# Reworked last accumulation of the merge stage: explicit TensorE order for the final rows, the sample rows, the norm transposes and the first up-projection

A Trainium2 kernel in Tile, reviewed for correctness before it was run.

## The reference

~~~python
import jax, jax.numpy as jnp
from jax import lax
import numpy as np
D_MODEL = 1024
BATCH = 1
SEQ = 1024
DEPTH = 1
DEC_BATCH = 1
DEC_SEQ = 32
PAST_LEN = 512
CHUNK = 64
Q_BLOCK = 128
H_A = 8
NOPE = 64
ROPE = 32
DV = 64
Q_RANK = 384
KV_RANK = 256
ROPE_BASE = 10000.0
H_B = 8
D_HB = 64
D_FF = 2816
CONV_W = 3
EPS = 1e-6
NEG = -1e30
MLA_SCALE = (NOPE + ROPE) ** -0.5
SB_SCALE = D_HB ** -0.5
IN_SPLITS = [int(v) for v in np.cumsum([Q_RANK, KV_RANK, ROPE, H_B * D_HB, H_B * D_HB, H_B * D_HB, D_MODEL])]
N_IN = Q_RANK + KV_RANK + ROPE + 3 * H_B * D_HB + 2 * D_MODEL
kernel_name = "mla_stickbreaking_gated_hybrid_streaming_step"
def rms_norm(x, g):
    xf = x.astype(jnp.float32)
    y = xf * lax.rsqrt(jnp.mean(xf * xf, axis=-1, keepdims=True) + EPS)
    return (y * g.astype(jnp.float32)).astype(x.dtype)
def rope_tables(pos, dtype):
    inv = ROPE_BASE ** (-jnp.arange(0, ROPE, 2, dtype=jnp.float32) / ROPE)
    ang = pos.astype(jnp.float32)[:, None] * inv[None, :]
    return jnp.cos(ang).astype(dtype), jnp.sin(ang).astype(dtype)
def apply_rope(x, cos, sin):
    x1, x2 = x[..., :ROPE // 2], x[..., ROPE // 2:]
    return jnp.concatenate([x1 * cos - x2 * sin, x2 * cos + x1 * sin], axis=-1)
def mixer_inputs(h, pos, w_in, g_q_lat, w_uq, g_kv_lat):
    B, T, _ = h.shape
    p = h @ w_in
    q_lat, c_kv, k_r, q_b, k_b, v_b, g_a, g_b = jnp.split(p, IN_SPLITS, axis=-1)
    q = (rms_norm(q_lat, g_q_lat) @ w_uq).reshape(B, T, H_A, NOPE + ROPE)
    cos, sin = rope_tables(pos, h.dtype)
    q_nope = q[..., :NOPE]
    q_rope = apply_rope(q[..., NOPE:], cos[:, None, :], sin[:, None, :])
    k_rope = apply_rope(k_r, cos, sin)
    c_kv = rms_norm(c_kv, g_kv_lat)
    shp = (B, T, H_B, D_HB)
    return (q_nope, q_rope, c_kv, k_rope, q_b.reshape(shp), k_b.reshape(shp), v_b.reshape(shp),
            jax.nn.sigmoid(g_a), jax.nn.sigmoid(g_b))
def expand_latent(c_kv, w_uk, w_uv):
    B, S, _ = c_kv.shape
    return (c_kv @ w_uk).reshape(B, S, H_A, NOPE), (c_kv @ w_uv).reshape(B, S, H_A, DV)
def mla_attend(q_nope, q_rope, qpos, k_nope, k_rope, v, kpos):
    s = (jnp.einsum('bqhd,bshd->bhqs', q_nope, k_nope)
         + jnp.einsum('bqhr,bsr->bhqs', q_rope, k_rope)).astype(jnp.float32) * MLA_SCALE
    mask = (kpos[None, :] // CHUNK) <= (qpos[:, None] // CHUNK)
    p = jax.nn.softmax(jnp.where(mask, s, NEG), axis=-1)
    return jnp.einsum('bhqs,bshd->bqhd', p.astype(v.dtype), v)
def sb_attend(q, qpos, k, v, kpos):
    z = jnp.einsum('bqhd,bshd->bhqs', q, k).astype(jnp.float32) * SB_SCALE
    mask = kpos[None, :] < qpos[:, None]
    sp = jnp.where(mask, jax.nn.softplus(z), 0.0)
    later = lax.cumsum(sp, axis=3, reverse=True) - sp
    a = jnp.where(mask, jnp.exp(jax.nn.log_sigmoid(z) - later), 0.0)
    return jnp.einsum('bhqs,bshd->bqhd', a.astype(v.dtype), v)
def sweep_query_blocks(attend, qs, qpos, kvs, kpos):
    B, T = qs[0].shape[:2]
    nb = T // Q_BLOCK
    qs_b = tuple(jnp.moveaxis(q.reshape((B, nb, Q_BLOCK) + q.shape[2:]), 1, 0) for q in qs)
    qpos_b = qpos.reshape(nb, Q_BLOCK)
    def body(args):
        return attend(*args[:-1], args[-1], *kvs, kpos)
    out = lax.map(body, qs_b + (qpos_b,))
    return jnp.moveaxis(out, 0, 1).reshape((B, T) + out.shape[3:])
def conv_ffn(h, conv_state, w_up, conv_w, conv_b, w_down):
    T = h.shape[1]
    u = h @ w_up
    u_ext = jnp.concatenate([conv_state, u], axis=1)
    y = conv_b
    for i in range(CONV_W):
        y = y + conv_w[i] * u_ext[:, i:i + T]
    a, b = jnp.split(y, 2, axis=-1)
    return (jax.nn.gelu(a, approximate=True) * b) @ w_down, u_ext[:, T:]
def encoder_layer(x, c, pos, past, w_ada, b_ada, g_pre_mix, g_post_mix, g_pre_ffn, g_post_ffn,
                  w_in, g_q_lat, w_uq, g_kv_lat, w_uk, w_uv, w_proj_a, w_proj_b, w_out,
                  w_up, conv_w, conv_b, w_down):
    B, T, _ = x.shape
    ada = jax.nn.silu(c) @ w_ada + b_ada
    sh1, sc1, gt1, sh2, sc2, gt2 = [a[:, None, :] for a in jnp.split(ada, 6, axis=-1)]
    h = rms_norm(x, g_pre_mix) * (1 + sc1) + sh1
    q_nope, q_rope, c_kv, k_rope, q_b, k_b, v_b, g_a, g_b = mixer_inputs(h, pos, w_in, g_q_lat, w_uq, g_kv_lat)
    if past is None:
        k_nope, v_a = expand_latent(c_kv, w_uk, w_uv)
        o_a = sweep_query_blocks(mla_attend, (q_nope, q_rope), pos, (k_nope, k_rope, v_a), pos)
        o_b = sweep_query_blocks(sb_attend, (q_b,), pos, (k_b, v_b), pos)
        conv_state = jnp.zeros((B, CONV_W - 1, 2 * D_FF), x.dtype)
    else:
        past_ckv, past_krope, past_k, past_v, conv_state = past
        kpos = jnp.arange(past_ckv.shape[1] + T, dtype=jnp.int32)
        k_nope, v_a = expand_latent(jnp.concatenate([past_ckv, c_kv], axis=1), w_uk, w_uv)
        o_a = mla_attend(q_nope, q_rope, pos, k_nope, jnp.concatenate([past_krope, k_rope], axis=1), v_a, kpos)
        o_b = sb_attend(q_b, pos, jnp.concatenate([past_k, k_b], axis=1),
                        jnp.concatenate([past_v, v_b], axis=1), kpos)
    merged = (g_a * (o_a.reshape(B, T, H_A * DV) @ w_proj_a)
              + g_b * (o_b.reshape(B, T, H_B * D_HB) @ w_proj_b))
    x = x + gt1 * rms_norm(merged @ w_out, g_post_mix)
    h2 = rms_norm(x, g_pre_ffn) * (1 + sc2) + sh2
    f, new_conv = conv_ffn(h2, conv_state, w_up, conv_w, conv_b, w_down)
    x = x + gt2 * rms_norm(f, g_post_ffn)
    return x, (c_kv, k_rope, k_b, v_b, new_conv)
def setup_inputs(seed: int = 0) -> dict:
    key = jax.random.key(seed)
    ks = iter(jax.random.split(key, 40))
    nrm = lambda shape, s=1.0: jax.random.normal(next(ks), shape, jnp.float32) * s
    gain = lambda n: 1.0 + nrm((DEPTH, n), 0.05)
    L = DEPTH
    return {
        "x_prompt": nrm((BATCH, SEQ, D_MODEL)),
        "x_sample": nrm((DEC_BATCH, DEC_SEQ, D_MODEL)),
        "cache_mla_ckv": nrm((L, DEC_BATCH, PAST_LEN, KV_RANK)),
        "cache_mla_krope": nrm((L, DEC_BATCH, PAST_LEN, ROPE)),
        "cache_sb_k": nrm((L, DEC_BATCH, PAST_LEN, H_B, D_HB)),
        "cache_sb_v": nrm((L, DEC_BATCH, PAST_LEN, H_B, D_HB)),
        "state_ffn_conv": nrm((L, DEC_BATCH, CONV_W - 1, 2 * D_FF)),
        "c_prompt": nrm((BATCH, D_MODEL)),
        "c_sample": nrm((DEC_BATCH, D_MODEL)),
        "w_ada": nrm((L, D_MODEL, 6 * D_MODEL), D_MODEL ** -0.5),
        "b_ada": nrm((L, 6 * D_MODEL), 0.01),
        "g_pre_mix": gain(D_MODEL),
        "g_post_mix": gain(D_MODEL),
        "g_pre_ffn": gain(D_MODEL),
        "g_post_ffn": gain(D_MODEL),
        "w_in": nrm((L, D_MODEL, N_IN), D_MODEL ** -0.5),
        "g_q_lat": gain(Q_RANK),
        "w_uq": nrm((L, Q_RANK, H_A * (NOPE + ROPE)), Q_RANK ** -0.5),
        "g_kv_lat": gain(KV_RANK),
        "w_uk": nrm((L, KV_RANK, H_A * NOPE), KV_RANK ** -0.5),
        "w_uv": nrm((L, KV_RANK, H_A * DV), KV_RANK ** -0.5),
        "w_proj_a": nrm((L, H_A * DV, D_MODEL), (H_A * DV) ** -0.5),
        "w_proj_b": nrm((L, H_B * D_HB, D_MODEL), (H_B * D_HB) ** -0.5),
        "w_out": nrm((L, D_MODEL, D_MODEL), D_MODEL ** -0.5),
        "w_up": nrm((L, D_MODEL, 2 * D_FF), D_MODEL ** -0.5),
        "conv_w": nrm((L, CONV_W, 2 * D_FF), CONV_W ** -0.5),
        "conv_b": nrm((L, 2 * D_FF), 0.01),
        "w_down": nrm((L, D_FF, D_MODEL), D_FF ** -0.5),
    }
def reference(x_prompt, x_sample, cache_mla_ckv, cache_mla_krope, cache_sb_k, cache_sb_v, state_ffn_conv,
              c_prompt, c_sample, w_ada, b_ada, g_pre_mix, g_post_mix, g_pre_ffn, g_post_ffn,
              w_in, g_q_lat, w_uq, g_kv_lat, w_uk, w_uv, w_proj_a, w_proj_b, w_out,
              w_up, conv_w, conv_b, w_down):
    past_len = cache_mla_ckv.shape[2]
    pos_p = jnp.arange(x_prompt.shape[1], dtype=jnp.int32)
    pos_s = past_len + jnp.arange(x_sample.shape[1], dtype=jnp.int32)
    xp, xs = x_prompt, x_sample
    st_p = [[] for _ in range(5)]
    st_s = [[] for _ in range(5)]
    for l in range(DEPTH):
        w = (w_ada[l], b_ada[l], g_pre_mix[l], g_post_mix[l], g_pre_ffn[l], g_post_ffn[l],
             w_in[l], g_q_lat[l], w_uq[l], g_kv_lat[l], w_uk[l], w_uv[l], w_proj_a[l], w_proj_b[l], w_out[l],
             w_up[l], conv_w[l], conv_b[l], w_down[l])
        xp, sp = encoder_layer(xp, c_prompt, pos_p, None, *w)
        past = (cache_mla_ckv[l], cache_mla_krope[l], cache_sb_k[l], cache_sb_v[l], state_ffn_conv[l])
        xs, ss = encoder_layer(xs, c_sample, pos_s, past, *w)
        for i in range(5):
            st_p[i].append(sp[i])
            st_s[i].append(ss[i])
    p_ckv, p_kr, p_k, p_v, p_conv = [jnp.stack(a, axis=0) for a in st_p]
    s_ckv, s_kr, s_k, s_v, s_conv = [jnp.stack(a, axis=0) for a in st_s]
    return (xp, xs, p_ckv, p_kr, p_k, p_v, p_conv, s_ckv, s_kr, s_k, s_v, s_conv)
_drawn_inputs = setup_inputs
def setup_inputs(seed=0):
    import zlib
    import numpy as np
    out = dict(_drawn_inputs(seed))
    spreads = {}
    factors = {'cache_mla_krope': 2.693, 'b_ada': 3.413, 'g_q_lat': 8.0, 'conv_b': 8.0}
    for name, (base, spread) in spreads.items():
        noise = np.random.default_rng([zlib.crc32(name.encode()), seed]).standard_normal(out[name].shape)
        drawn = base * np.exp(spread * noise) if base else spread * noise
        out[name] = __import__('jax').numpy.asarray(drawn.astype(out[name].dtype))
    for name, factor in factors.items():
        out[name] = (out[name] * factor).astype(out[name].dtype)
    return out
~~~

## The kernel before

This version passed the check below.

Parts that the change does not touch are left out, as marked.

~~~python
import numpy as np
from contextlib import ExitStack
from itertools import chain
import concourse.bass as bass
import concourse.tile as tile
from concourse import mybir
F32 = mybir.dt.float32
F32R = mybir.dt.float32r
BF16 = mybir.dt.bfloat16
AF = mybir.ActivationFunctionType
ALU = mybir.AluOpType
AX = mybir.AxisListType
PSUM = bass.MemoryType.PSUM
DRAM = bass.MemoryType.DRAM
P = 128
D = 1024
KT = 8
TP = 1024
TS = 32
T = TP + TS
NB = 352
PAST = 512
KS = PAST + TS
NH = 8
FF = 2816
NCH = FF // P
EPS = 1e-6
NEG = -1e30
N_IN = 4256
BIG = 1056
NK = 2
UW = 1060
YW = 1058
HC = 528
UT = 1060
class K:
# ... lines 37 to 43 left out
    BUFS = {"A": 5, "Q": 3, "big": 3, "o": 2, "QZ": 1, "t": 5, "mh": 4, "ml": 4, "dh": 3, "dl": 3, "ada": 1, "G": 1, "Gs": 1, "xs": 1, "jk": 1, "s": 3, "pv": 1, "tr": 2, "mm": 2, "KSm": 1, "VSm": 1, "ObH": 1, "ObL": 1}
    def tl(self, pool, shape, dt=F32, tag=None):
        return pool.tile(shape, dt, tag=tag, name=self.nm(tag or "t"), bufs=self.BUFS.get(tag))
# ... lines 47 to 50 left out
    def lo(self, out, full, hi):
        return self.nc.vector.tensor_tensor(out, full, hi.bitcast(F32), ALU.subtract)
    def mm3(self, ps, lh, ll, rh, rl, start, stop):
        m = self.nc.tensor.matmul
        m(ps, lh, rh, start=start, stop=False)
# ... lines 56 to 63 left out
    def wsplit(self, raw, n=1024):
# ... lines 65 to 68 left out
        return h, l
    def rstd(self, ss, n, rows):
        nc = self.nc
        v = self.tl(self.sm, [P, 1], F32, "rv")
# ... lines 73 to 75 left out
        return r
    def sumsq(self, src, rows, pool, tag, width=1024):
        junk = self.tl(pool, [P, width], F32, tag)
        junk = (junk.bitcast(BF16) if width == 512 else junk)[:, : src.shape[-1]]
# ... lines 80 to 82 left out
    def consts(self):
        nc, a = self.nc, self.a
        nc.scalar.preload_act_table_set("natural_log_exp_and_others")
        c = self.cp = self.ctx.enter_context(self.tc.tile_pool(name="const", bufs=1))
        self.sm = self.ctx.enter_context(self.tc.tile_pool(name="small", bufs=4))
        self.ps = self.ctx.enter_context(self.tc.tile_pool(name="ps", bufs=2, space=PSUM))
        self.dr = self.ctx.enter_context(self.tc.tile_pool(name="scratch", bufs=1, space=DRAM))
        self.W = self.ctx.enter_context(self.tc.tile_pool(name="w", bufs=2))
        def ct(shape, dt=F32, name="c"):
            return c.tile(shape, dt, name=self.nm(name))
# ... lines 93 to 130 left out
    def ada_prep(self, tp):
# ... lines 132 to 147 left out
        self.cT = self.cp.tile([P, 8, 32], F32, name="cT")
        nc.vector.memset(self.cT, 0.0)
        nc.vector.tensor_copy(self.cT[:, :, 0:2], ps[:, 0:16].rearrange("p (j k) -> p k j", j=2))
        self.gtd = self.dr.tile([2, 2, D], F32, name="gtd")
        self.ada_todo = [(v, k) for v in range(2, 6) for k in range(KT)]
    def ada_step(self, n, pool, tp):
        nc, a = self.nc, self.a
        ps = self.bank("mm")
# ... lines 156 to 173 left out
    def ada_turn(self):
        nc, v = self.nc, self.ada_sum
        self.ada_sum = None
        if v is not None:
# ... lines 178 to 186 left out
            if v in (2, 5):
                for j in range(4):
                    nc.gpsimd.dma_start(self.gtd[v // 3, :, j * 256 : j * 256 + 256], self.acc[32 * j : 32 * j + 2])
    def gain(self, out, v, g0, k0=0, n=8):
        k = slice(k0, k0 + n)
        self.nc.vector.scalar_tensor_tensor(
            out[:, k], self.adaT[:, v, k], 1.0, self.gvT[:, g0 + k0 : g0 + k0 + n].unsqueeze(2).broadcast_to([P, n, 2]),
            ALU.add, ALU.mult)
    def ada_half(self, hf, wp, tp):
        nc, a = self.nc, self.a
        acc = self.tl(tp, [P, 256], F32, f"ada{hf}")
# ... lines 198 to 215 left out
        self.gain(self.g1, 1, 0, 4 * hf, 4)
    def norm_T(self, t0, xs, g, sv, tp, k0=0, k1=KT):
        nc = self.nc
        if t0 < 8:
# ... lines 220 to 239 left out
        else:
# ... lines 241 to 250 left out
            self.lo(l, f, h)
    def quarters(self, dst, src, eng=None):
        for j in range(4):
            c = slice(j * 256, j * 256 + 256)
            if dst.shape[0] == P:
                (eng or self.nc.sync).dma_start(dst[32 * j : 32 * j + 32], src[:, c])
            else:
                eng.dma_start(dst[:, c], src[32 * j : 32 * j + 32])
    def rstd_s(self, f, tp):
        nc = self.nc
        junk = self.tl(tp, [P, 512], F32, "hf")[:, :256]
# ... lines 262 to 268 left out
    def new_H(self):
        self.Hp = self.tc.alloc_tile_pool(name=self.nm("H"), bufs=1, side="right", reuse_waits="tile")
        self.Hht = self.Hp.tile([P, KT, T], F32R, name=self.nm("hh"))
        self.Hlt = self.Hp.tile([P, KT, T], F32R, name=self.nm("hl"))
        self.Hh = [self.Hht[:, k] for k in range(KT)]
        self.Hl = [self.Hlt[:, k] for k in range(KT)]
    def stage_h(self):
# ... lines 276 to 278 left out
        with self.tc.tile_pool(name="st_h", bufs=2, reuse_waits="tile") as tp, self.tc.tile_pool(name="wada", bufs=8, reuse_waits="tile") as wp:
# ... lines 280 to 309 left out
            norm(8, 1)
    def mtile(self, wh, wl, xh, xl, blocks, nk, tags="mm"):
        tags = tags.split()
        for i, (c0, n) in enumerate(blocks):
# ... lines 314 to 318 left out
    BLK = ((0, NB), (NB, NB), (2 * NB, NB))
# ... lines 320 to 335 left out
    def sb_pair(self, p):
# ... lines 337 to 366 left out
        def ev_out(name, after=None):
            def ev(tr, t0, n, r):
                st = self.tl(self.Sp, [P, n * P], F32, "nat" if n > 1 else "nat1")
                nc.scalar.copy(st[:r, : n * P], tr[:r, : n * P])
# ... lines 371 to 380 left out
        V = self.tl(self.Sp, [P, 8, 2, P], F32R, "V")
        vf = self.tl(self.At, [P, BIG], F32, "big")
        wh, wl = self.w_in_tile(v0)
        for c0, n, ps in self.mtile(wh, wl, self.Hh, self.Hl, self.BLK, KT):
            nc.scalar.copy(vf[:, c0 : c0 + n], ps[:, :n])
        def vsplit(st, tr, t0, n, r):
            if t0 < 8:
                sv = st.rearrange("r (j h d) -> r j h d", j=4, h=2)
# ... lines 389 to 394 left out
        def score(h, ps, i, c0, n, last):
            q = slice(i * P, (i + 1) * P)
            Q, KH, KL = (Qe, KHe, KLe) if h == 0 else (Qo, KHo, KLo)
# ... lines 398 to 409 left out
    ORDER = """
# ... lines 411 to 443 left out
    def sb_piece(self, A, ps, c0, n, seen):
# ... lines 445 to 458 left out
        return first
    def turn(self, u, jb, at):
        nc = self.nc
        tr = self.bank("tr")
# ... lines 463 to 493 left out
    def sb_weights(self, pieces, w):
        nc = self.nc
        A = self.tl(self.At, [P, TP], F32, "A")
# ... lines 497 to 512 left out
    def mla_weights(self, pieces, w):
        nc = self.nc
        B = self.tl(self.At, [P, TP], F32, "A")
# ... lines 516 to 584 left out
    def ptrans_sample(self, B):
        nc = self.nc
        PT = self.tl(self.At, [P, TP], F32, "A")
# ... lines 588 to 606 left out
    def sb_sample(self, b):
        nc, a = self.nc, self.a
        os = self.osb
        QZ = self.tl(self.sm2, [P, 4, 64], F32, "QZ")
# ... lines 611 to 640 left out
        B = self.sb_weights(pieces[::-1], KS)
        PT = self.ptrans_sample(B)
# ... lines 643 to 668 left out
    def att_pools(self):
        nc = self.nc
        self.sm2 = self.At = self.tc.alloc_tile_pool(name="att", bufs=2, reuse_waits="tile")
# ... lines 672 to 674 left out
        for i in range(1):
            h = self.At.tile([P, 512], F32R, name=self.nm("ptd"), bufs=1)
            l = self.At.tile([P, 512], F32R, name=self.nm("ptd"), bufs=1)
# ... lines 678 to 681 left out
        self.qt = self.At.tile([P, T], F32, name="qt", bufs=1)
        nc.sync.dma_start(self.qt, self.a["k_ropeq"])
        self.obd, self.oad = ([self.dr.tile([P, T], F32, name=f"{n}{k}") for k in range(4)] for n in ("ob", "oa"))
        self.gd = self.dr.tile([16, P, T], F32, name="gd")
        self.pbd = self.dr.tile([8, P, T], F32, name="pbd")
        self.x1d = self.dr.tile([8, P, D], F32, name="x1d")
        self.x1s = self.dr.tile([P, 256], F32, name="x1s")
    def stage_sb(self):
        nc = self.nc
        S = self.Sp = self.tc.alloc_tile_pool(name="sb", bufs=2, reuse_waits="tile")
        self.qsb = S.tile([P, 4, TS], F32, name="qsb", bufs=1)
        self.ksb = S.tile([P, 4, TS], F32, name="ksb", bufs=1)
        self.vsb = S.tile([TS, 512], F32, name="vsb", bufs=1)
        self.osb = S.tile([P, 4, TS], F32, name="osb", bufs=1)
        self.KLz = [S.tile([P, TP], F32R, name=self.nm("KLz"), bufs=1) for _ in range(2)]
# ... lines 697 to 728 left out
    def stage_lat(self):
        nc, a = self.nc, self.a
        L = self.Lp = self.tc.alloc_tile_pool(name="lat", bufs=1, reuse_waits="tile")
        t1 = lambda w, dt=F32R: L.tile([P, w], dt, name=self.nm("lat"))
# ... lines 733 to 739 left out
        self.QZm = L.tile([P, 4, 64], F32, name="QZm")
        self.QRm = L.tile([P, 8, TS], F32, name="QRm")
        lp = self.tc.alloc_tile_pool(name="lt", bufs=2, reuse_waits="tile")
# ... lines 743 to 780 left out
        KR = self.KR
# ... lines 782 to 831 left out
    def stage_mla(self):
        nc, a = self.nc, self.a
        O = self.Op = self.tc.alloc_tile_pool(name="mlo", bufs=2, side="right", reuse_waits="tile")
        M = self.tc.alloc_tile_pool(name="mla", bufs=2, side="right", reuse_waits="tile")
        qt = self.qt
        QZ, QR = self.QZm, self.QRm
        nc.vector.memset(QZ, 0.0)
        K0 = [O.tile([P, T], F32R, name=self.nm(n), bufs=1) for n in ("KH", "KL")]
        KHs, KLs = ([x[:, :TP], M.tile([P, TP], F32R, name=self.nm(n), bufs=1)] for x, n in zip(K0, ("KH", "KL")))
        Vs = None
        for p in range(4):
# ... lines 843 to 846 left out
            h = self.tl(self.W, [P, 1024], F32R, "wh")
            l = self.tl(self.W, [P, 1024], F32R, "wl")
            rq = raw[:, 0:576].rearrange("p (k h c) -> p k h c", k=3, h=2)
            hq, lq = (x[:, 0:768].rearrange("p (k h c) -> p k h c", k=3, h=2) for x in (h, l))
# ... lines 851 to 857 left out
            KH, KL = ([x[(2 * p + e) % NK] for e in range(2)] for x in (KHs, KLs))
            gt = "mm" if p else "mm s s"
            QH, QL = [], []
            def values():
# ... lines 862 to 867 left out
                for t in range(0, 8, 2):
                    ps = self.bank(gt.split()[t // 2 % len(gt.split())])
                    for j in range(2):
                        tk = slice((t + j) * P, (t + j + 1) * P)
                        for k in range(2):
                            self.mm3(ps[:, j * 256 : j * 256 + 256], self.CPh[k][:, tk], self.CPl[k][:, tk],
                                     h[:, k * 256 : k * 256 + 256], l[:, k * 256 : k * 256 + 256], k == 0, k == 1)
                    pv = ps.rearrange("r (j q h d) -> r j q h d", j=2, q=2, h=2)
# ... lines 876 to 886 left out
            def queries():
                for e in range(2):
# ... lines 889 to 895 left out
                    nc.vector.tensor_copy(QR[64:128, 2 * p + e], qf[64:128, TP:T])
                    QH.append(qh)
                    QL.append(ql)
            if p == 0:
                Vs = values()
# ... lines 901 to 935 left out
            self.proj_b(p, M)
        q = lambda: [self.tl(O, [P, T], F32R, g) for g in ("QH", "QL")]
        q0, q1 = q(), q()
        self.xh, self.xl = zip(q1, q0, K0, o3)
        ks = (1, 2, 0)
        for k in ks:
            f = self.tl(self.At, [P, BIG], F32, "big")
            nc.sync.dma_start(f, self.oad[k])
# ... lines 944 to 948 left out
        self.w2 = raw[2]
        for m, tags in enumerate(("mm mm s", "s s")):
            h, l = self.split_proj(raw[m])
            self.pa.append((h, l, [self.bank(g) for g in tags.split()]))
            for ps, (c0, n) in zip(self.pa[m][2], self.BLK[::-1]):
                for k in ks:
                    self.mm3(ps[:, :n], h[:, k], l[:, k], self.xh[k][:, c0 : c0 + n], self.xl[k][:, c0 : c0 + n], k == 1, False)
        z = self.tl(self.sm, [P, 1], F32, "ss")
        with self.tc.issue_after(self.exp.ins):
            nc.scalar.activation(z, self.epsc, AF.Sigmoid)
        M.release()
# ... lines 960 to 978 left out
    def mla_sample_expand(self, b, M):
# ... lines 980 to 991 left out
        for t in range(5):
            r = P if t < 4 else TS
            tk = slice(t * P, t * P + r)
            ps = self.bank("mm")
            for k in range(2):
                self.mm3(ps[:r, :256], CSh[k][:, tk], CSl[k][:, tk], h[:, 1, k], l[:, 1, k], k == 0, k == 1)
            nc.scalar.copy(VSm[:r, t], ps[:r, :256])
        return KSm, VSm
    def mla_sample(self, b, M, QZ, QR, KSm, VSm):
        nc = self.nc
        if b == 0:
            self.osm = self.sm2.tile([P, 4, TS], F32, name=self.nm("os"), tag="os", bufs=1)
        pieces = []
        for j in range(2):
# ... lines 1006 to 1009 left out
            for pp in range(2):
                nc.tensor.matmul(ps[64 * pp : 64 * pp + 64, :272], QZ[:, 2 * b + pp], KSm[:, pp, c],
                                 start=False, stop=True, skip_group_check=True)
            pieces.append((ps, j * 272, 272))
        PT = self.ptrans_sample(self.mla_weights(pieces, KS))
        def vals(kt, pp):
# ... lines 1016 to 1029 left out
    def proj_b(self, i, M):
        nc, a = self.nc, self.a
        NQ = T // 4
# ... lines 1033 to 1035 left out
        for k in range(4):
            f = self.tl(self.At, [P, 512], F32, "nat")[:, :NQ]
            nc.sync.dma_start(f, self.obd[k][:, c0 : c0 + NQ])
            self.hi(oh[:, k], f)
            self.lo(ol[:, k], f, oh[:, k])
        for m in range(KT):
            raw = self.wload([(0, 512, a["w_proj_b"][0, :, m * P : m * P + P].rearrange("(k p) c -> p k c", p=P), 4)])
            h, l = (x[:, :512].rearrange("p (k c) -> p k c", k=4) for x in self.wsplit(raw, 512))
            for _, n, ps in self.mtile(h, l, [oh[:, k] for k in range(4)], [ol[:, k] for k in range(4)], ((0, NQ),), 4):
                g = self.tl(self.At, [P, 512], F32, "nat")
                nc.scalar.copy(g[:, :n], ps[:, :n])
                nc.gpsimd.dma_start(self.pbd[m, :, c0 : c0 + n], g[:, :n])
    def natural(self, facc, lhs, ws, first, done=None, tags="s"):
        nc = self.nc
        n = 0
        self.added = [None, None]
        for t in range(8):
            tk = slice(t * P, t * P + P)
            for h in range(2):
                hs = slice(h * 512, h * 512 + 512)
                ps = self.bank(tags.split()[n % len(tags.split())])
                n += 1
                for i, ((lh, ll), (wh, wl)) in enumerate(zip(lhs, ws)):
                    self.mm3(ps, lh[:, tk], ll[:, tk], wh[:, hs], wl[:, hs], i == 0, i == len(lhs) - 1)
                if first:
                    nc.scalar.copy(facc[t][:, hs], ps)
                else:
                    self.added[h] = nc.vector.tensor_tensor(facc[t][:, hs], facc[t][:, hs], ps, ALU.add).ins
            if done:
                done(t)
    def natural_s(self, facc, lhs, ws, first, done=None):
        nc = self.nc
        ps = self.bank("pv")
        mm = [(x, w) for x, wl in zip(lhs, ws) for w in wl]
        for i, (x, w) in enumerate(mm):
            for j in range(4):
                nc.tensor.matmul(ps[32 * j : 32 * j + 32, :256], x, w[:, j * 256 : j * 256 + 256],
                                 start=i == 0, stop=i == len(mm) - 1)
        if first:
            nc.scalar.copy(facc[8], ps[:, :256])
        else:
            nc.vector.tensor_tensor(facc[8], facc[8], ps[:, :256], ALU.add)
        if done:
            done(8)
    def new_facc(self, pool):
        return [pool.tile([P, D] if t < 8 else [P, 256], F32, name=self.nm("facc")) for t in range(9)]
    def dsplit(self, pool, raw, tags="dh dl"):
        h, l = (self.tl(pool, [P, D], F32R, g) for g in tags.split())
        self.hi(h, raw)
        self.lo(l, raw, h)
        return h, l
    def gate_rows(self, i, gname, G, Gs, tmp, tmps):
        nc, g = self.nc, self.a[gname][0]
        nc.sync.dma_start(G, self.gtd[i, 0].partition_broadcast(P))
        nc.sync.dma_start(tmp, g.partition_broadcast(P))
        nc.vector.tensor_tensor(G, G, tmp, ALU.mult)
        for j in range(4):
            r, c = slice(32 * j, 32 * j + 32), slice(256 * j, 256 * j + 256)
            nc.sync.dma_start(Gs[r], self.gtd[i, 1, c].partition_broadcast(32))
            nc.sync.dma_start(tmps[r], g[c].partition_broadcast(32))
        nc.vector.tensor_tensor(Gs, Gs, tmps, ALU.mult)
    def post(self, f, rs, G, x, eng=None):
        nc = self.nc
        nc.vector.scalar_tensor_tensor(f, f, rs, G, ALU.mult, ALU.mult)
        (eng or nc.vector).tensor_tensor(f, f, x, ALU.add)
    def stage_merge(self):
        nc, a = self.nc, self.a
        E = self.E = self.tc.alloc_tile_pool(name="acc", bufs=1, reuse_waits="tile")
        facc = self.facc = self.new_facc(E)
        E3 = self.E3 = self.tc.alloc_tile_pool(name="work", bufs=2, reuse_waits="tile")
        m0 = [self.tl(E3, [P, T], F32R, g) for g in ("mh", "ml")]
        xh, xl = self.xh, self.xl
        lhs, lhs_s, ws = [], [], []
        def nat(n, first=False, done=None):
            b = lambda x: x.bitcast(F32)
            self.natural_s(facc, lhs_s[:n], [(b(h), b(l)) for h, l in ws[:n]], first, done)
            self.natural(facc, lhs[:n], ws[:n], first, done)
            del lhs[:n], lhs_s[:n], ws[:n]
        for m in range(KT):
            mc = slice(m * P, (m + 1) * P)
            h, l, banks = self.pa.pop(0) if self.pa else (*self.split_proj(self.w_proj_a(m) if m > 2 else self.w2), [])
            gs = []
            for s in (0, 1):
                g = self.tl(E3, [P, UW], F32, "t")[:, :T]
                nc.sync.dma_start(g, self.gd[8 * s + m])
                nc.scalar.activation(g, g, AF.Sigmoid)
                gs.append(g)
            mh, ml = m0 if m == 0 else [self.tl(E3, [P, T], F32R, g) for g in ("mh", "ml")]
            ga, gb = gs
            pb = self.tl(E3, [P, UW], F32, "t")[:, :T]
            nc.sync.dma_start(pb, self.pbd[m])
            nc.vector.tensor_tensor(gb, gb, pb, ALU.mult)
            blks = self.BLK[::-1] if banks else self.BLK
            for (c0, n), ps in zip(blks, banks):
                self.mm3(ps[:, :n], h[:, 3], l[:, 3], xh[3][:, c0 : c0 + n], xl[3][:, c0 : c0 + n], False, True)
            banks = [(*b, ps) for b, ps in zip(blks, banks)]
            for c0, n, ps in chain(banks, self.mtile(h, l, xh, xl, blks[len(banks) :], 4, {1: "tr", 2: "tr mm mm"}.get(m, "mm tr"))):
                c = slice(c0, c0 + n)
                nc.vector.tensor_tensor(ga[:, c], ps[:, :n], ga[:, c], ALU.mult)
            nc.vector.tensor_tensor(ga, ga, gb, ALU.add)
            self.hi(mh, ga)
            self.lo(ml, ga, mh)
            ms = self.tl(E3, [P, TS], F32, "gs")
            nc.vector.tensor_copy(ms, ga[:, TP:T])
            lhs.append((mh, ml))
            lhs_s.append(ms)
            raw = self.tl(self.W, [P, D], F32, "wr")
            nc.sync.dma_start(raw, a["w_out"][0, mc])
            ws.append(self.dsplit(E3, raw, "dh dl" if m % 4 < 3 else "dr dr"))
            if m in (2, 4):
                nat(2, m == 2)
        self.Op.release()
        H = self.Hp = self.tc.alloc_tile_pool(name="h2", bufs=1, side="right", reuse_waits="tile")
        self.B1h, self.B1l, self.B2h, self.B2l = (H.tile([P, 4, HC], F32R, name=self.nm("B")) for _ in range(4))
        Fp = self.Fp = self.tc.alloc_tile_pool(name="h2f", bufs=1, side="right", reuse_waits="tile")
        self.f2 = Fp.tile([P, KT, HC], F32, name="f2")
        G = self.tl(E3, [P, UW], F32, "t")[:, :D]
        tmp = self.tl(E3, [P, UW], F32, "t")[:, :D]
        Gs = self.tl(E3, [P, 256], F32, "Gs")
        xs, tmps = (self.tl(E3, [P, 512], F32, g)[:, :256] for g in ("jk", "hf"))
        self.gate_rows(0, "g_post_mix", G, Gs, tmp, tmps)
        xn, rs = [], []
        def done(t):
            f = facc[t]
            if t == 8:
                self.quarters(xs, a["x_sample"][0])
                self.post(f, self.rstd_s(f, E3), Gs, xs)
                nc.gpsimd.dma_start(self.x1s, f)
                nc.vector.tensor_scalar(xs, f, self.rstd_s(f, E3), None, ALU.mult)
                self.norm_2(8, [xs], E3)
                return
            rs.append(self.rstd(self.sumsq(f, P, E3, "jk", 512), D, P))
            if t:
                with self.tc.issue_after(self.added[1]):
                    resid(t - 1)
            if t == 7:
                first = ((self.B1h, self.B1l), (self.B2h, self.B2l))
                self.first = [self.up_half(self.up_set[0], first, ("mm", "mm"))]
                resid(7)
                self.first.append(self.up_half(self.up_set[1], first, ("s", "s")))
        def resid(t):
            f = facc[t]
            x = self.tl(E3, [P, UW], F32, "t")[:, :D]
            nc.sync.dma_start(x, a["x_prompt"][0, t * P : (t + 1) * P])
            self.post(f, rs[t], G, x, None)
            nc.sync.dma_start(self.x1d[t], f)
            r = self.rstd(self.sumsq(f, P, E3, "jk", 512), D, P)
            if t < 6:
                self.hi(x, f, r)
            else:
                nc.vector.tensor_scalar(x, f, r, None, ALU.mult)
            xn.append(x)
            if t % 2:
                self.norm_2(t - 1, xn[-2:], E3)
        self.up_set = [self.wsplit(self.w_up(0)), self.wsplit(self.w_up(NCH))]
        nat(4, False, done)
        E3.release()
        E.release()
    def norm_2(self, t0, xs, tp):
        nc, g = self.nc, self.g2
        if t0 < 8:
            c = (t0 % 4) * P
            cs = slice(c, c + 256)
            for k in range(0, KT, 2):
                tr = self.bank("tr")
                f = self.tl(tp, [P, 512], F32, "hf").rearrange("p (k c) -> p k c", k=2) if t0 < 4 else self.f2[:, k : k + 2, cs]
                for e in range(2):
                    kc = slice((k + e) * P, (k + e) * P + P)
                    for j, x in enumerate(xs):
                        o = e * 256 + j * P
                        nc.tensor.transpose(tr[:, o : o + P], x[:, kc], self.idt)
                for e in range(2):
                    b, sc, x = self.adaT[:, 3, k + e, 0:1], g[:, k + e, 0:1], tr[:, e * 256 : e * 256 + 256]
                    if t0 == 6 and e:
                        nc.vector.tensor_scalar(f[:, e], x, sc, b, ALU.mult, ALU.add)
                    else:
                        nc.scalar.activation(f[:, e], x, AF.Identity, bias=b, scale=sc)
                if t0 < 4:
                    h, l = (x[:, k % 4 : k % 4 + 2, cs] for x in ((self.B1h, self.B1l) if k < 4 else (self.B2h, self.B2l)))
                    nc.vector.tensor_copy(h, f)
                    self.lo(l, f, h)
        else:
            tr = self.bank("tr")
            for c in range(2):
                nc.tensor.transpose(tr[:, c * P : c * P + P], xs[0][:, c * P : c * P + P], self.idt)
            f = self.tl(tp, [P, 512], F32, "hf")[:, :256].rearrange("p (k t) -> p k t", t=TS)
            for k in range(KT):
                j, c = k // 2, k % 2
                nc.scalar.activation(f[:, k], tr[:, c * P + 32 * j : c * P + 32 * j + 32],
                                     AF.Identity, bias=self.adaT[:, 3, k, 1:2], scale=g[:, k, 1:2])
            for k, h, l in ((0, self.B1h, self.B1l), (4, self.B2h, self.B2l)):
                x, h, l = f[:, k : k + 4, 0:16], h[:, :, 512:HC], l[:, :, 512:HC]
                nc.vector.tensor_copy(h, x)
# ... lines 1229 to 1235 left out
        return raw
    HB = ((0, 256), (256, 272))
    def part(self, s, i):
        return [x[:, 512 * i : 512 * i + 512].rearrange("p (k c) -> p k c", k=4) for x in s]
    def prod(self, ps, blk, w, x, first):
        m = self.nc.tensor.matmul
        c0, n = self.HB[blk]
        c = slice(c0, c0 + n)
        for k in range(4):
            m(ps[:, :n], w[0][:, k], x[0][:, k, c], start=first and k == 0, stop=False, skip_group_check=True)
            m(ps[:, :n], w[0][:, k], x[1][:, k, c], start=False, stop=False, skip_group_check=True)
            m(ps[:, :n], w[1][:, k], x[0][:, k, c], start=False, stop=k == 3, skip_group_check=True)
    def up_half(self, w, xs, tags):
        banks = [self.bank(g) for g in tags]
        for b, ps in enumerate(banks):
            for i, x in enumerate(xs):
                self.prod(ps, b, self.part(w, i), x, i == 0)
        return banks
    def up_first(self, xt, yt):
        A = self.up_set.pop(0)
        X, Y = [self.bank(xt) for _ in range(2)], [self.bank(g) for g in yt]
        for ps, i, x in ((X, 0, (self.B1h, self.B1l)), (Y, 1, (self.B2h, self.B2l))):
            for b in range(2):
                self.prod(ps[b], b, self.part(A, i), x, True)
        return X, Y
    def stage_up(self):
        nc, a = self.nc, self.a
        F = self.F = self.tc.alloc_tile_pool(name="ffn", bufs=1, reuse_waits="tile")
        FT = self.FT = self.tc.alloc_tile_pool(name="ffnt", bufs=1, reuse_waits="tile")
        f2, B1h, B1l, B2h, B2l = self.f2, self.B1h, self.B1l, self.B2h, self.B2l
        T4, B4, T2, T1, T3 = ([FT.tile([P, 4, HC], F32R, name=self.nm("T")) for _ in range(2)] for _ in range(5))
        bufs = {"u": 5, "S": 2, "q1": 1, "q2": 1, "q3": 1, "wh": 1, "wl": 1, "gs": 4}
        add = nc.vector.tensor_tensor
        def tl(shape, dt, tag):
            return F.tile(shape, dt, tag=tag, name=self.nm(tag), bufs=bufs[tag])
        self.ftl = tl
        self.B = ((B1h, B1l), (B2h, B2l), T2, T1, T3, T4, B4)
        self.gdn = self.dr.tile([NCH // 2, P, 7 * 512], F32, name="gdn")
        self.n_set = 2
        def split(raw, n=1024):
            self.n_set += 1
            if self.n_set % 3 == 0:
                h, l = (tl([P, 1024], F32R, g) for g in ("wh", "wl"))
                self.hi(h[:, :n], raw[:, :n])
                self.lo(l[:, :n], raw[:, :n], h[:, :n])
                return h, l
            return self.wsplit(raw, n)
        def where(half, blk):
            c0, n = self.HB[blk]
            m = min(n, 512 - c0)
            yield slice(0, m), slice(2 + 512 * half + c0, 2 + 512 * half + c0 + m)
            if m < n:
                yield slice(m, n), slice(1028 + 16 * half, 1044 + 16 * half)
        cs = [slice(c0, c0 + n) for c0, n in self.HB]
        ns = [n for _, n in self.HB]
        part, prod = self.part, self.prod
        def row(cc):
            u = tl([P, UT], F32, "u")
            nc.gpsimd.memset(u[:, 0:2], 0.0)
            nc.gpsimd.tensor_copy(u[:, 1026:1028], self.cvT[:, 4:6, cc])
            return u
        def up(ch):
            Z = [None] * 2
            def plus(u, half, b, ps, q):
                c0 = self.HB[b][0]
                for s, d in where(half, b):
                    add(u[:, d], ps[:, s], q[:, c0 + s.start : c0 + s.stop], ALU.add)
            ra = self.w_up(ch)
            self.up_set.append(split(ra))
            X, Y = self.up_first(("mm", "tr")[ch % 2], ("s", "s"))
            yield
            ua = row(ch)
            q1, q2 = (tl([P, HC], F32, g) for g in ("q1", "q2"))
            for b in range(2):
                nc.scalar.copy(q1[:, cs[b]], X[b][:, : ns[b]])
            for b in range(2):
                plus(ua, 0, b, Y[b], q1)
            yield
            rb = self.w_up(NCH + ch)
            S1 = tl([P, 1024], F32, "S")
            add(S1[:, 512:], rb[:, :512], rb[:, 512:], ALU.add)
            add(S1[:, :512], S1[:, 512:], ra[:, :512], ALU.subtract)
            A = split(S1)
            yield
            for b in range(2):
                prod(X[b], b, part(A, 0), self.B[2], False)
                nc.scalar.copy(q2[:, cs[b]], X[b][:, : ns[b]])
            for b in range(2):
                Z[b] = self.bank("s")
                prod(Z[b], b, part(A, 1), self.B[3], True)
            yield
            S2 = tl([P, 1024], F32, "S")
            add(S2[:, :512], ra[:, :512], rb[:, :512], ALU.subtract)
            add(S2[:, 512:], ra[:, 512:], S1[:, :512], ALU.subtract)
            A = split(S2)
            if ch % 2 == 0:
                tokens()
            q3 = tl([P, HC], F32, "q3")
            ub = row(NCH + ch)
            for b in range(2):
                prod(X[b], b, part(A, 0), self.B[4], False)
                nc.scalar.copy(q3[:, cs[b]], X[b][:, : ns[b]])
                plus(ub, 1, b, Z[b], q3)
            yield
            A4 = split(rb[:, 512:], 512)
            for b in range(2):
                prod(X[b], b, part(A4, 0), self.B[5], False)
                for s, d in where(0, b):
                    nc.scalar.copy(ub[:, d], X[b][:, s])
            yield
            for b in range(2):
                prod(Z[b], b, part(A, 1), self.B[6], False)
                plus(ua, 1, b, Z[b], q2)
            finish(ch, ua, ub)
        def finish(ch, ua, ub):
            ys = []
            for i, (u, cc) in enumerate(((ua, ch), (ub, NCH + ch))):
# ... lines 1353 to 1356 left out
                else:
                    y = self.Rp.tile([P, YW], F32, tag="ge", name=self.nm("ge"), bufs=1)
                nc.scalar.activation(y, u[:, 2:1060], AF.Identity, bias=self.cvT[:, 3, cc : cc + 1],
                                     scale=self.cvT[:, 2, cc : cc + 1])
                for w in (1, 0):
                    nc.vector.scalar_tensor_tensor(y, u[:, w : w + YW], self.cvT[:, w, cc : cc + 1], y,
                                                   ALU.mult, ALU.add)
                ys.append(y)
            ya, yb = ys
            nc.scalar.activation(ya, ya, AF.Gelu_apprx_tanh)
            nc.vector.tensor_tensor(ya, ya, yb, ALU.mult)
            gs = tl([P, TS], F32, "gs") if ch < NCH - 1 else self.Rp.tile([P, TS], F32, name=self.nm("gs"))
            nc.vector.tensor_copy(gs, ya[:, 1026:1058])
            self.gs.append((ch, gs))
            if ch % 2 == 0:
                self.ge = ya
# ... lines 1373 to 1389 left out
        b12, b22 = f2[:, 0:4], f2[:, 4:8]
        fl = lambda x: x.bitcast(F32)
        def both(d, c, x):
            self.hi(d[0][:, :, c], x)
# ... lines 1394 to 1404 left out
        def sums1():
            for c in blocks:
                x = b12[:, :, c]
                add(x, x, fl(B1h[:, :, c]), ALU.subtract)
                add(x, x, fl(B1l[:, :, c]), ALU.subtract)
                both(T1, c, x)
        def sums2():
# ... lines 1412 to 1415 left out
        def sums4():
            for c in blocks:
                x = b22[:, :, c]
                add(x, fl(B2h[:, :, c]), x, ALU.subtract)
                add(x, x, fl(B2l[:, :, c]), ALU.add)
                both(T4, c, x)
        def evac(u, half, banks):
            for b in range(2):
                for s, d in where(half, b):
                    nc.scalar.copy(u[:, d], banks[b][:, s])
        self.gs, self.pend = [], None
        B1, B12 = ((B1h, B1l), (B2h, B2l)), (T4, B4)
        ua, ub = row(0), row(NCH)
        evac(ua, 0, self.first[0])
        evac(ub, 0, self.first[1])
        wa, wb = self.up_set
        self.up_set = []
        va = split(self.w_up(1))
        split2()
        uc = row(1)
        evac(uc, 0, self.up_half(va, B1, ("s", "pv")))
        sums3()
        evac(ua, 1, self.up_half(wa, B12, ("tr", "tr")))
        vb = split(self.w_up(NCH + 1))
        sums1()
        evac(ub, 1, self.up_half(wb, B12, ("mm", "mm")))
        ud = row(NCH + 1)
        evac(ud, 0, self.up_half(vb, B1, ("s", "s")))
        sums2()
        evac(uc, 1, self.up_half(va, B12, ("s", "pv")))
        finish(0, ua, ub)
        evac(ud, 1, self.up_half(vb, B12, ("tr", "tr")))
        u2 = up(2)
        next(u2)
        sums4()
        next(u2)
        next(u2)
        finish(1, uc, ud)
        next(u2)
# ... lines 1455 to 1457 left out
        self.Rp = self.tc.alloc_tile_pool(name="dn", bufs=1, side="right", reuse_waits="tile")
# ... lines 1459 to 1470 left out
    def dn(self):
        return self.Rp.tile([P, D], F32, tag="dr", name=self.nm("dr"), bufs=3)
# ... lines 1473 to 1483 left out
    def stage_down(self):
        nc, a, tl = self.nc, self.a, self.ftl
        self.FT.release()
        G2 = self.tc.alloc_tile_pool(name="down", bufs=1, reuse_waits="tile")
        NJ = NCH // 2
        steps = [(j, min(2, NJ - j)) for j in range(0, NJ, 2)]
        g2 = lambda shape, dt=F32: G2.tile(shape, dt, name=self.nm("d"))
# ... lines 1491 to 1526 left out
        m = nc.tensor.matmul
        def add3(ps, gh, gl, wh, wl, start, stop):
            m(ps, gh, wh, start=start, stop=False, skip_group_check=True)
            m(ps, gh, wl, start=False, stop=False, skip_group_check=True)
            m(ps, gl, wh, start=False, stop=stop, skip_group_check=True)
        def product(banks, s, weights, first, more=None, part=range(6)):
            for i, (j, n) in enumerate(steps):
                if i not in part:
# ... lines 1535 to 1544 left out
        X = [self.bank(g) for g in ("mm", "mm", "tr", "tr")]
# ... lines 1546 to 1564 left out
        Y = [self.bank(g) for g in ("s", "s", "s", "pv")]
# ... lines 1566 to 1582 left out
        Z = [self.bank(g) for g in ("s", "s", "s", "pv")]
# ... lines 1584 to 1601 left out
        for t, x in zip((0, 4, 1, 5, 2, 6, 3, 7), x1):
            nc.sync.dma_start(x, self.x1d[t])
        def out(t, done, ps, c0):
            x = x1.pop(0)
            s, v, r = (self.tl(self.sm, [P, 1], F32, n) for n in ("ss", "rv", "rs"))
# ... lines 1607 to 1666 left out
_INS = ["x_prompt", "x_sample", "cache_mla_ckv", "cache_mla_krope", "cache_sb_k", "cache_sb_v", "state_ffn_conv",
# ... lines 1668 to 1670 left out
_OUTS = [("y_p", (1, TP, D)), ("y_s", (1, TS, D)),
# ... lines 1672 to 1691 left out
def kernel(**inputs):
# ... lines 1693 to 1698 left out
    for n, x in host.items():
        arrays[f"in_{n}_dram"] = x
        a[n] = nc.dram_tensor(f"in_{n}_dram", x.shape, mybir.dt.from_np(x.dtype), kind="ExternalInput").ap()
    for i, (n, shape) in enumerate(_OUTS):
        a[n] = nc.dram_tensor(f"out_{i}_dram", shape, F32, kind="ExternalOutput").ap()
# ... lines 1704 to 1708 left out
~~~

## The change

The last accumulation of `merged @ w_out` moves into `last_rows`, which fixes the TensorE order by hand with `manual_schedule`. It starts three half rows on the three weights that are ready early, adds the fourth weight, and then threads the sample-row work and the norm transposes between later matmuls as generator steps. The transposes of each pair of rows are split in two halves (`norm_2(..., k0, k1)`), and the last pair is woven into `up_half` through `then`. The aim is that TensorE never idles while the vector and scalar engines finish residuals and norms.

~~~diff
--- before.py
+++ after.py
@@ -1044,12 +1044,11 @@
             for _, n, ps in self.mtile(h, l, [oh[:, k] for k in range(4)], [ol[:, k] for k in range(4)], ((0, NQ),), 4):
                 g = self.tl(self.At, [P, 512], F32, "nat")
                 nc.scalar.copy(g[:, :n], ps[:, :n])
                 nc.gpsimd.dma_start(self.pbd[m, :, c0 : c0 + n], g[:, :n])
-    def natural(self, facc, lhs, ws, first, done=None, tags="s"):
+    def natural(self, facc, lhs, ws, first, tags="s"):
         nc = self.nc
         n = 0
-        self.added = [None, None]
         for t in range(8):
             tk = slice(t * P, t * P + P)
             for h in range(2):
                 hs = slice(h * 512, h * 512 + 512)
@@ -1059,12 +1058,10 @@
                     self.mm3(ps, lh[:, tk], ll[:, tk], wh[:, hs], wl[:, hs], i == 0, i == len(lhs) - 1)
                 if first:
                     nc.scalar.copy(facc[t][:, hs], ps)
                 else:
-                    self.added[h] = nc.vector.tensor_tensor(facc[t][:, hs], facc[t][:, hs], ps, ALU.add).ins
-            if done:
-                done(t)
-    def natural_s(self, facc, lhs, ws, first, done=None):
+                    nc.vector.tensor_tensor(facc[t][:, hs], facc[t][:, hs], ps, ALU.add)
+    def natural_s(self, facc, lhs, ws, first):
         nc = self.nc
         ps = self.bank("pv")
         mm = [(x, w) for x, wl in zip(lhs, ws) for w in wl]
         for i, (x, w) in enumerate(mm):
@@ -1074,10 +1071,43 @@
         if first:
             nc.scalar.copy(facc[8], ps[:, :256])
         else:
             nc.vector.tensor_tensor(facc[8], facc[8], ps[:, :256], ALU.add)
-        if done:
-            done(8)
+    def last_rows(self, facc, lhs, ws, sample, row, turned, tail):
+        nc, nk = self.nc, len(lhs)
+        banks = {}
+        def half(t, h, ks):
+            tk, hs = slice(t * P, t * P + P), slice(h * 512, h * 512 + 512)
+            if 0 in ks:
+                banks[t, h] = self.bank("s")
+            ps = banks[t, h]
+            for k in ks:
+                (lh, ll), (wh, wl) = lhs[k], ws[k]
+                self.mm3(ps, lh[:, tk], ll[:, tk], wh[:, hs], wl[:, hs], k == 0, k == nk - 1)
+            if nk - 1 in ks:
+                nc.vector.tensor_tensor(facc[t][:, hs], facc[t][:, hs], ps, ALU.add)
+                if h:
+                    row(t)
+        few, ks = range(nk - 1), range(nk)
+        begun = ((0, 0), (0, 1), (1, 0))
+        for t, h in begun:
+            half(t, h, few)
+        for t, h in begun:
+            half(t, h, (nk - 1,))
+        s8 = sample()
+        next(s8)
+        half(1, 1, ks)
+        next(s8)
+        for t in range(2, 8):
+            for h in range(2):
+                half(t, h, ks)
+                if t == 2:
+                    next(s8, None)
+                elif t % 2:
+                    if h == 0:
+                        turn = turned(t - 3)
+                    next(turn)
+        tail(turned(6))
     def new_facc(self, pool):
         return [pool.tile([P, D] if t < 8 else [P, 256], F32, name=self.nm("facc")) for t in range(9)]
     def dsplit(self, pool, raw, tags="dh dl"):
         h, l = (self.tl(pool, [P, D], F32R, g) for g in tags.split())
@@ -1105,12 +1135,14 @@
         E3 = self.E3 = self.tc.alloc_tile_pool(name="work", bufs=2, reuse_waits="tile")
         m0 = [self.tl(E3, [P, T], F32R, g) for g in ("mh", "ml")]
         xh, xl = self.xh, self.xl
         lhs, lhs_s, ws = [], [], []
-        def nat(n, first=False, done=None):
+        def nat_s(n, first):
             b = lambda x: x.bitcast(F32)
-            self.natural_s(facc, lhs_s[:n], [(b(h), b(l)) for h, l in ws[:n]], first, done)
-            self.natural(facc, lhs[:n], ws[:n], first, done)
+            self.natural_s(facc, lhs_s[:n], [(b(h), b(l)) for h, l in ws[:n]], first)
+        def nat(n, first):
+            nat_s(n, first)
+            self.natural(facc, lhs[:n], ws[:n], first)
             del lhs[:n], lhs_s[:n], ws[:n]
         for m in range(KT):
             mc = slice(m * P, (m + 1) * P)
             h, l, banks = self.pa.pop(0) if self.pa else (*self.split_proj(self.w_proj_a(m) if m > 2 else self.w2), [])
@@ -1153,51 +1185,55 @@
         tmp = self.tl(E3, [P, UW], F32, "t")[:, :D]
         Gs = self.tl(E3, [P, 256], F32, "Gs")
         xs, tmps = (self.tl(E3, [P, 512], F32, g)[:, :256] for g in ("jk", "hf"))
         self.gate_rows(0, "g_post_mix", G, Gs, tmp, tmps)
-        xn, rs = [], []
-        def done(t):
+        xn = []
+        def sample():
+            f = facc[8]
+            nat_s(4, False)
+            self.quarters(xs, a["x_sample"][0])
+            yield
+            self.post(f, self.rstd_s(f, E3), Gs, xs)
+            nc.gpsimd.dma_start(self.x1s, f)
+            yield
+            r = self.rstd_s(f, E3)
+            nc.vector.tensor_scalar(xs, f, r, None, ALU.mult)
+            yield
+            self.norm_2(8, [xs], E3)
+        def row(t):
             f = facc[t]
-            if t == 8:
-                self.quarters(xs, a["x_sample"][0])
-                self.post(f, self.rstd_s(f, E3), Gs, xs)
-                nc.gpsimd.dma_start(self.x1s, f)
-                nc.vector.tensor_scalar(xs, f, self.rstd_s(f, E3), None, ALU.mult)
-                self.norm_2(8, [xs], E3)
-                return
-            rs.append(self.rstd(self.sumsq(f, P, E3, "jk", 512), D, P))
-            if t:
-                with self.tc.issue_after(self.added[1]):
-                    resid(t - 1)
-            if t == 7:
-                first = ((self.B1h, self.B1l), (self.B2h, self.B2l))
-                self.first = [self.up_half(self.up_set[0], first, ("mm", "mm"))]
-                resid(7)
-                self.first.append(self.up_half(self.up_set[1], first, ("s", "s")))
-        def resid(t):
-            f = facc[t]
+            rs = self.rstd(self.sumsq(f, P, E3, "jk", 512), D, P)
             x = self.tl(E3, [P, UW], F32, "t")[:, :D]
             nc.sync.dma_start(x, a["x_prompt"][0, t * P : (t + 1) * P])
-            self.post(f, rs[t], G, x, None)
+            self.post(f, rs, G, x, None)
             nc.sync.dma_start(self.x1d[t], f)
             r = self.rstd(self.sumsq(f, P, E3, "jk", 512), D, P)
             if t < 6:
                 self.hi(x, f, r)
             else:
                 nc.vector.tensor_scalar(x, f, r, None, ALU.mult)
             xn.append(x)
-            if t % 2:
-                self.norm_2(t - 1, xn[-2:], E3)
+        def turned(t0):
+            x = xn[:2]
+            del xn[:2]
+            for k in (0, 4):
+                self.norm_2(t0, x, E3, k, k + 4)
+                yield
+        def tail(turn):
+            first = ((self.B1h, self.B1l), (self.B2h, self.B2l))
+            self.first = [self.up_half(self.up_set[0], first, ("mm", "mm")),
+                          self.up_half(self.up_set[1], first, ("s", "s"), lambda: next(turn))]
         self.up_set = [self.wsplit(self.w_up(0)), self.wsplit(self.w_up(NCH))]
-        nat(4, False, done)
+        with self.tc.manual_schedule(engines={mybir.EngineType.PE}):
+            self.last_rows(facc, lhs, ws, sample, row, turned, tail)
         E3.release()
         E.release()
-    def norm_2(self, t0, xs, tp):
+    def norm_2(self, t0, xs, tp, k0=0, k1=KT):
         nc, g = self.nc, self.g2
         if t0 < 8:
             c = (t0 % 4) * P
             cs = slice(c, c + 256)
-            for k in range(0, KT, 2):
+            for k in range(k0, k1, 2):
                 tr = self.bank("tr")
                 f = self.tl(tp, [P, 512], F32, "hf").rearrange("p (k c) -> p k c", k=2) if t0 < 4 else self.f2[:, k : k + 2, cs]
                 for e in range(2):
                     kc = slice((k + e) * P, (k + e) * P + P)
@@ -1244,13 +1280,15 @@
         for k in range(4):
             m(ps[:, :n], w[0][:, k], x[0][:, k, c], start=first and k == 0, stop=False, skip_group_check=True)
             m(ps[:, :n], w[0][:, k], x[1][:, k, c], start=False, stop=False, skip_group_check=True)
             m(ps[:, :n], w[1][:, k], x[0][:, k, c], start=False, stop=k == 3, skip_group_check=True)
-    def up_half(self, w, xs, tags):
+    def up_half(self, w, xs, tags, then=None):
         banks = [self.bank(g) for g in tags]
         for b, ps in enumerate(banks):
             for i, x in enumerate(xs):
                 self.prod(ps, b, self.part(w, i), x, i == 0)
+            if then:
+                then()
         return banks
     def up_first(self, xt, yt):
         A = self.up_set.pop(0)
         X, Y = [self.bank(xt) for _ in range(2)], [self.bank(g) for g in yt]
~~~

## The check

The check is the build for the chip, then a run in the instruction-level simulator with its race detector on. The run must end, and the outputs must be finite and agree with the reference within bounds. The ways it can end:

A. it passes
B. a data race: two accesses to the same memory (SBUF, PSUM or DRAM) that nothing orders, a PSUM bank conflict among them
C. a semaphore race: a wait that different increments can meet, or an increment or clear that is not ordered with a wait and can change what the wait sees
D. deadlock or hang: instructions wait on each other for ever, whether the build finds the cycle, the simulator stops, or the run times out
E. NaN or inf turns up in an output or on the way
F. wrong values: finite, but they differ from the reference by more than the check allows
G. a read of memory that was never written or still holds another tile's data, or an access out of bounds
H. the build refuses the kernel: no space, an operand or instruction that the hardware rules do not allow, or a check of the builder such as low-precision accumulation
I. the chip stops the program with an error

## The review, before the run

**Generator counts.** `sample()` has three yields and a tail. It is advanced once after the begun halves, once after `half(1, 1, ks)`, and twice at `t == 2` with `next(s8, None)`, so every segment runs. `turned(0)`, `turned(2)` and `turned(4)` each get two `next` calls at t = 3, 5 and 7. `turned(6)` gets its two from the two banks of `up_half`. `xn` holds at least two rows at each call, in the right order. Safe.

**PSUM tag "s" (3 slots).** The three begun halves take all three banks. Their groups are in separate banks, so the interleaved starts cannot clear each other, which agrees with the zero-region rule on the Trainium skill's PSUM page. `start` is `k == 0` and `stop` is `k == nk - 1`, with nk = 4. `half(1, 1)` waits only for the add of (0,0), and that add needs nothing from later TensorE work. Safe.

**Tag "t" (5 slots).** G stays for the whole phase. x0 to x3 fill the other four. x4 waits for the second half of `turned(0)`, which precedes it in TensorE order. Safe.

**Tag "gs".** It is absent from `BUFS`, so it appears to take the pool's 2 slots. The copies for m = 6 and 7 then wait for the `natural_s` matmuls of m = 4 and 5. Those now come after the begun halves, but the begun halves do not read `gs`. Safe.

**Values.** B1/B2 columns 0–511 are filled by `turned(0)` and `turned(2)`, and columns 512–527 by `norm_2(8)`. All of this comes before `tail`. `turned(6)` writes only `f2`, so placing it between `up_half` banks changes nothing. Sums keep their k order.

**Tag "jk" (`"jk": 1`): the place that deserves the least trust.** `xs` is a "jk" tile of pool E3. So is the junk tile of every `self.sumsq(f, P, E3, "jk", 512)` in `row`. `gate_rows` does not write `xs`; its first write is `self.quarters(xs, a["x_sample"][0])`.

In the old code `done(8)` ran before any row's `sumsq`. `xs` was therefore written, used, transposed and released before the first junk tile. The new code order is:

1. `row(0)`: two junk tiles, both released.
2. First `next(s8)`: `quarters` writes `xs`, which takes the only "jk" slot.
3. `half(1, 1, ks)` calls `row(1)`: its first `sumsq` needs "jk" and must wait for the release of `xs`.
4. Second `next(s8)`: `self.post(f, self.rstd_s(f, E3), Gs, xs)`.
5. At t = 2: the second `rstd_s`, the scaling of `xs`, then `norm_2(8, [xs], E3)`, the last reader of `xs`.

The wait in step 3 would be harmless if the sample chain could pass `row(1)`. The small statistics close that path. `sumsq` and `rstd` take their [P, 1] tiles from `self.sm` under shared tags: `rstd` shows "rv", and `out` names "ss", "rv" and "rs". The body of `rstd_s` is not shown, but it returns the same kind of statistic and almost certainly uses these tags.

Tiles of one tag are first written in code order. The sample's "ss"/"rv" tiles therefore come after those of `row(1)`, even with 4 slots and some of them free.

The cycle is:
- `row(1)`'s `sumsq` waits for the "jk" slot held by `xs`.
- `xs` is released only after the transposes of `norm_2(8)`.
- Those transposes need the scaled `xs`, hence both `rstd_s` results.
- The first `rstd_s` must write its statistic after `row(1)`'s, which comes from the blocked `sumsq`.

Freedom to reorder VectorE or ScalarE work does not break this, because every edge is a data dependence, a slot or the tag order. The builder should find no instruction to issue. A separate tag for `xs`, or two "jk" slots, would remove the cycle.

The remaining doubt is the hidden body of `rstd_s`: if it shares no tag with `row`, the sample chain drains and the kernel passes.

Chances: A 0.20, B 0.02, C 0.01, D 0.68, E 0.01, F 0.03, G 0.02, H 0.03, I 0.00

Forecast: D

## The result

The version deadlocked.

~~~text
DeadlockException: Deadlock detected!
Tile wh_2416_12537 (needed by I-12539, InstActivation from kernel.py::50) is waiting for a slot of tag 'wh' of pool 'w' (bufs=2); all of that tag's slots are held by wh_2256_11651, wh_2259_11657.
Tile wr_2430_12793 (needed by I-12794, InstDMACopy from kernel.py::1270) is waiting for a slot of tag 'wr' of pool 'w' (bufs=2); all of that tag's slots are held by wr_2404_12396, wr_2415_12535.
Tile jk_2275_11777 (needed by I-11779, InstActivation from kernel.py::81) is waiting for a slot of tag 'jk' of pool 'work' (bufs=1); all of that tag's slots are held by jk_2253_11635.
Tile t_2334_12011 (needed by I-12012, InstDMACopy from kernel.py::1206) is waiting for a slot of tag 't' of pool 'work' (bufs=5); all of that tag's slots are held by t_2250_11632, t_2268_11708, t_2279_11784, t_2302_11858, t_2319_11943.
If the tiles on a line above must be live at the same time, raise bufs= for their tag or give some of them another tag.
  line 1742, in kernel: with tile.TileContext(nc) as tc:
~~~

## The repair

A later version passed the same check. Against the failing version:

~~~diff
--- before.py
+++ after.py
@@ -1178,19 +1178,19 @@
                 nat(2, m == 2)
         self.Op.release()
         H = self.Hp = self.tc.alloc_tile_pool(name="h2", bufs=1, side="right", reuse_waits="tile")
         self.B1h, self.B1l, self.B2h, self.B2l = (H.tile([P, 4, HC], F32R, name=self.nm("B")) for _ in range(4))
         Fp = self.Fp = self.tc.alloc_tile_pool(name="h2f", bufs=1, side="right", reuse_waits="tile")
         self.f2 = Fp.tile([P, KT, HC], F32, name="f2")
         G = self.tl(E3, [P, UW], F32, "t")[:, :D]
         tmp = self.tl(E3, [P, UW], F32, "t")[:, :D]
         Gs = self.tl(E3, [P, 256], F32, "Gs")
-        xs, tmps = (self.tl(E3, [P, 512], F32, g)[:, :256] for g in ("jk", "hf"))
+        xs, tmps = self.tl(E3, [P, 256], F32, "xs"), self.tl(E3, [P, 512], F32, "hf")[:, :256]
         self.gate_rows(0, "g_post_mix", G, Gs, tmp, tmps)
         xn = []
         def sample():
             f = facc[8]
             nat_s(4, False)
             self.quarters(xs, a["x_sample"][0])
             yield
             self.post(f, self.rstd_s(f, E3), Gs, xs)
             nc.gpsimd.dma_start(self.x1s, f)
~~~

## Why

**The fault.** `xs` shares the tag "jk" with the junk tile of every `self.sumsq(f, P, E3, "jk", 512)`, and `BUFS` gives that tag one slot (`"jk": 1`). The lines that bring them together are `xs, tmps = (self.tl(E3, [P, 512], F32, g)[:, :256] for g in ("jk", "hf"))` and the new placing of `sample()` among the calls of `row`.

**Who holds and who waits.** Names count up by one per tile. G is `t_2250`, so tmp, Gs and xs are 2251, 2252 and 2253. The holder `jk_2253` is therefore `xs`.

For the waiter, count on from `t_2268`, the x tile of `row(0)`. This takes one name per bank and four per statistic (jk, ss, rv, rs):

- The second statistic of `row(0)` takes 2269 to 2272.
- The "pv" bank of `natural_s` is 2273.
- The bank of `half(1, 1, ks)` is 2274.
- The first junk tile of `row(1)` is 2275.
- Three more names lead to the x of `row(1)` at 2279, and the message does list `t_2279`.

The waiter `jk_2275` is thus the first junk tile of `row(1)`. Its instruction is at kernel.py::81, inside `sumsq`.

**Code order of first writes on "jk".** The two junk tiles of `row(0)` come first, then `xs` through `self.quarters(xs, a["x_sample"][0])`, then the junk tile of `row(1)`. The holder precedes the waiter. `xs` is done only after its last reader, the transposes of `norm_2(8, [xs], E3)`. In the code that is three `next(s8)` steps later, after `row(1)` and even `row(2)`.

**Why the wait never ends.** To finish with `xs`, the sample chain must pass both `rstd_s` calls, which stand after `row(1)` in the code. If they draw their [P, 1] statistics from the same tags as `row(1)`, their first writes must follow those of `row(1)`. Those come from the blocked `sumsq`, so the circle closes.

In the version before, `done(8)` ran the whole sample chain before any row's `sumsq`, so the lives of `xs` and the junk tiles never interleaved.

**The other lines of the message follow from this.** `t_2334` is the x tile of `row(4)`. It waits behind G and the x tiles of rows 0 to 3. Row 0's x is freed by `turned(0)`, which also needs row 1. The waits on "wh" and "wr" are for later weights, behind work that also waits.

**The repair.** The change is `xs, tmps = self.tl(E3, [P, 256], F32, "xs"), self.tl(E3, [P, 512], F32, "hf")[:, :256]`. `xs` gets its own tag, for which `BUFS` already holds `"xs": 1`. `row(1)` then finds "jk" free once the junk tiles of `row(0)` are released, and the sample chain can follow it.

This cures the cycle, since the edge from `row(1)` to `xs` is gone. It costs one [P, 256] tile. In that line only the tag of `xs` matters: its smaller shape saves space, and `tmps` keeps the same tag and shape. The tags "t", "wh" and "wr" are unchanged and the version passed, which confirms that those waits were consequences.

**Not settled.** The body of `rstd_s` is left out, and the message names no full tag among the statistics. That the closing edge is the write order of shared statistic tags is an inference. The deadlock shows only that the sample chain waits in some way for `row(1)`. Two slots for "jk" would also remove the wait of `row(1)` on `xs` (not run).

## On a chip

No program came out of the build, so nothing reached a chip. The Trainium skill's "Debugging Trainium Hangs" lists an unsatisfiable set of dependencies as a cause of kernel hangs, so the same circle of waits carried into the instructions should hang there too (not run). The circle itself rests on the code and the tool message, and its closing edge on the inference above.

## The review in hindsight

The review was right, and named both the tag and the waiter. The deciding step was listing the first writes on "jk" in the new code order: `row(0)`, then `quarters`, then "its first `sumsq` needs "jk" and must wait for the release of `xs`". It then did not stop at a wait. It asked whether the sample chain could pass `row(1)`, and found the write order of the shared statistic tags.

That last edge rests on "almost certainly uses these tags" for a body that is left out, and the review said so as its remaining doubt. The run agrees with the outcome but does not print that edge. The fix it proposed, "A separate tag for `xs`", is the one that passed. It cleared the tags "t", "s" and "gs". The "t" line in the message does not contradict this, because that wait follows from the one on "jk".

## What to carry to other kernels

When work is moved so that one tile's life now spans other work, list every tag with few slots in the new order of first writes. A long-lived tile must not share a one-slot tag with scratch that is taken while it is alive, unless its remaining steps can finish without that scratch. If it does, check whether the holder's remaining steps stand behind the waiter, including through the write order of other shared tags. In a deadlock message with several lines, look for the waiter that the others stand behind: here one changed tag cleared all four.
